# Transformer block: gated recurrence, attention, feed-forward, spatial gating, final norm

A Trainium2 kernel in raw Bass, and a series of changes to it. Each change is traced through the code, then its result is given.

Weights stream through a ring of four `raw` slots. The scalar engine rounds each slot into `w_hi`, the vector engine writes the rest into `w_lo`, and the tensor engine sums three products per tile into the two halves of `gp`, which `bank_free` counts as banks. Twelve matrix phases, `QF` to `Y_OUT`, run in order on the scalar, vector and tensor engines, and `evac` and `mid` callbacks empty the banks and interleave the recurrence, attention, norms and transposes. Many SBUF tensors share bytes through explicit offsets, for example in `shared` and `wide`. Ordering rests on semaphores: cumulative counts such as `op_ready` and `unit_used` order the engines among themselves, and `Chain.link` makes an engine wait for its own last instruction.

## The inputs

The reference program's inputs, by name, type and shape:

~~~text
x: float32 [1, 256, 2048]
w_in: float32 [1, 2048, 11264]
b_gate: float32 [1, 4096]
norm_mix: float32 [1, 2048]
norm_ffn: float32 [1, 2048]
hgrn_lb_logits: float32 [2, 1024]
hgrn_out_gain: float32 [1, 1024]
q_gain: float32 [1, 128]
k_gain: float32 [1, 128]
rel_bias: float32 [1, 8, 191]
w_proj_a: float32 [1, 1024, 2048]
w_proj_b: float32 [1, 1024, 2048]
w_out: float32 [1, 2048, 2048]
w_ffn_in: float32 [1, 2048, 11264]
w_ffn_out: float32 [1, 5632, 2048]
a_norm_2: float32 [1, 2048]
a_w_in_2: float32 [1, 2048, 12288]
a_v_gain_2: float32 [1, 4096]
a_w_s_2: float32 [1, 8, 128, 128]
a_b_s_2: float32 [1, 8, 128]
a_w_out_2: float32 [1, 4096, 2048]
b_norm_2: float32 [0, 2048]
b_w_in_2: float32 [0, 2048, 8192]
b_w_mix_2: float32 [0, 8, 512, 512]
b_w_out_2: float32 [0, 4096, 2048]
c_norm_2: float32 [0, 2048]
c_w_in_2: float32 [0, 2048, 8192]
c_w_mix_2: float32 [0, 4, 1024, 1024]
c_scale_2: float32 [0, 4096]
c_w_out_2: float32 [0, 4096, 2048]
final_norm_2: float32 [2048]
~~~

## The kernel

This version passes the check below. Parts that the changes do not touch are left out, as marked.

~~~python
from contextlib import ExitStack
import concourse.bass as bass
from concourse import mybir
ALU = mybir.AluOpType
ACT = mybir.ActivationFunctionType
F32 = mybir.dt.float32
F32R = mybir.dt.float32r
AX_X = mybir.AxisListType.X
P = 128
T = 256
TB = T // P
D = 2048
DT = D // P
H = 8
DH = 128
DM = H * DH
CHUNK = 64
N_REL = 191
REL_FUTURE = CHUNK - 1
FF = 5632
FT = FF // P
E2 = 4096
ET = E2 // P
G = 8
EPS = 1e-6
NEG = -3.0e38
LN_MIN = 2.0 ** -64
NB = 512
UK = 2
RING = 4
LEVELS = 8
MASKED = 7
EXT = 384
WARM = 8
# ... lines 35 to 42 left out
    def __init__(self, eng, sem):
        self.eng, self.sem, self.base, self.step, self.at = eng, sem, 0, 0, 0
    def value(self):
        return self.at + self.base if not self.step else self.step[0] * self.step[1] + (self.base + self.at)
    def link(self, instruction):
        instruction.then_inc(self.sem, 1)
        self.at += 1
        self.eng.wait_ge(self.sem, self.value())
    def enter(self, i, per):
        self.base, self.at, self.step = self.base + self.at, 0, (i, per)
    def leave(self, steps):
        assert self.at == self.step[1], (self.at, self.step[1])
        self.base, self.at, self.step = self.base + steps * self.step[1], 0, 0
def build(nc, x, w_in, b_gate, norm_mix, norm_ffn, lb_logits, out_gain, q_gain, k_gain, rel_bias,
# ... lines 57 to 59 left out
    with ctx:
        top = [(nc.sbuf_base + 63) // 64 * 64]
        def at(name, shape, offset, dt=F32):
            return nc.alloc_sbuf_tensor_at(name, [P] + shape, dt, offset=offset)
        def size(shape):
            n = 4
            for s in shape:
                n *= s
            return n
        def new(name, shape, dt=F32):
            offset = top[0]
            top[0] += (size(shape) + 31) // 32 * 32
            return at(name, shape, offset, dt)
        raw = new("raw", [RING, UK, NB])
        w_hi = new("w_hi", [RING, UK, NB], F32R)
        w_lo = new("w_lo", [RING, UK, NB], F32R)
        a_at = top[0]
        a_hi = new("a_hi", [DT, T], F32R)
        a_lo = new("a_lo", [DT, T], F32R)
        x_tok = new("x_tok", [TB, D])
        gain_fin = at("gain_fin", [1, D], a_at)
        shared = top[0]
        top[0] += 88 * 1024
        KB = 1024
        qf = at("qf", [2 * H, T], shared)
# ... lines 85 to 98 left out
        f_hi = at("f_hi", [T], shared + 80 * KB, F32R)
        f_lo = at("f_lo", [T], shared + 81 * KB, F32R)
        ff_hi = at("ff_hi", [FT, T], shared, F32R)
        ff_lo = at("ff_lo", [FT, T], shared + 44 * KB, F32R)
        v_g = at("v_g", [G, TB, NB], shared)
        y_lo = at("y_lo", [ET, T], shared, F32R)
        y_hi = at("y_hi", [ET, T], shared + 32 * KB, F32R)
        v_one = at("v_one", [TB, NB], shared + 64 * KB)
        u_act = at("u_act", [TB, NB], shared + 68 * KB)
        g_act = at("g_act", [TB, NB], shared + 72 * KB)
        y_one = at("y_one", [4, T], shared + 76 * KB)
        ws_t = at("ws_t", [TB, G, P], shared + 80 * KB)
        wide_at = top[0]
        wide = new("wide", [LEVELS, T])
        wide4 = wide[:].rearrange("p a t -> p (a t)")
        silu_g = wide4[:, 0:TB * NB].rearrange("p (b n) -> p b n", b=TB)
        ff_tok = wide4[:, TB * NB:2 * TB * NB].rearrange("p (b n) -> p b n", b=TB)
        ws_raw = at("ws_raw", [G, P], wide_at + 4 * KB)
        bs_all = at("bs_all", [G, P], wide_at)
        scan_at = top[0]
        scan = new("scan", [T])
        part = at("part", [T], scan_at)
        ident = new("ident", [P])
        flip = new("flip", [P])
        ones = new("ones", [P])
        p_t = new("p_t", [3 * P])
        vec_rows = at("vec_rows", [2, P], top[0])
        p_n = new("p_n", [3 * P])
        v_head = new("v_head", [TB, DH])
        q_head = new("q_head", [T])
        hank = new("hank", [T])
        total_at = top[0]
        new("total", [T])
        vec = new("vec", [2, P])
        lbw = new("lbw", [8, H])
        ident_r = new("ident_r", [H], F32R)
        small = new("small", [64])
        assert top[0] <= nc.sbuf_usable_end, top[0]
        ext_sb = p_t[0:H, 0:EXT]
        decay = [wide, wide_b]
        key_head = [q_head, hank]
        GAIN_MIX, GAIN_FFN, GAIN_A, B_GATE, V_GAIN, ROWS0 = 0, 16, 32, 48, 80, 112
        LB0, LB1, OUT_GAIN, Q_GAIN, K_GAIN, ROWS1 = 0, 8, 16, 24, 25, 26
        col = lambda c: vec[:, 0, c:c + 1]
        eps_c, gq_c = small[:, 0:1], small[:, 1:2]
        ssx, rx = small[:, 2:4], small[:, 4:6]
        mneg, psum_, rsum = small[:, 6:8], small[:, 8:10], small[:, 10:12]
        rv, rf = small[:, 12:14], small[:, 14:16]
        ssv = small[:, 16:32].rearrange("p (b g) -> p b g", b=TB)
        ssf = small[:, 32:40].rearrange("p (b g) -> p b g", b=TB)
        tot = small[:, 40:42]
        mpos = small[:, 42:44]
        r_tok = small[:, 44:46]
        pick = small[:, 46:46 + 2 * H - 1]
        r_x = at("r_x", [1, T], total_at)
        gp = ctx.enter_context(nc.psum_tensor("gp", [P, 2, 2, NB], F32))
        mx = ctx.enter_context(nc.psum_tensor("mx", [P, 4, NB], F32))
        turn_a, turn_b = mx[:, 2:4].rearrange("p a n -> p (a n)"), mx[:, 2:4].rearrange("p a (c t) -> p (a c) t", c=2)
        ext = nc.dram_tensor("ext", [H, EXT], F32, kind="Internal").ap()
        hankel = nc.dram_tensor("hankel", [H, P, T], F32, kind="Internal").ap()
        def sem(name):
            return ctx.enter_context(nc.semaphore(name))
        raw_in = [sem(f"raw_in{s}") for s in range(RING)]
        hi_ready = sem("hi_ready")
        lo_ready = sem("lo_ready")
        unit_used = sem("unit_used")
        bank_free = [sem(f"bank_free{i}") for i in range(2)]
        op_hi = sem("op_hi")
        op_ready = sem("op_ready")
        tile_turned = sem("tile_turned")
        tile_hi = sem("tile_hi")
        w_ready = sem("w_ready")
        y_ready = sem("y_ready")
        scale_ready = sem("scale_ready")
        x_in = [sem(f"x_in{q}") for q in range(4)]
        warm = sem("warm")
        vec_in = sem("vec_in")
        rel_in = sem("rel_in")
        ext_made = sem("ext_made")
        ext_out = sem("ext_out")
        hankel_out = sem("hankel_out")
        consts = sem("consts")
        gp_self = sem("gp_self")
        gain_mix_in = sem("gain_mix_in")
        x_rooted = sem("x_rooted")
        x_inverse = sem("x_inverse")
        x_spread = sem("x_spread")
        gates_ready = sem("gates_ready")
        act_self = sem("act_self")
        dve_self = sem("dve_self")
        turned = sem("turned")
        turned_out = sem("turned_out")
        vec_t = sem("vec_t")
        vec_ready = sem("vec_ready")
        lb_exp = sem("lb_exp")
        lb_max = sem("lb_max")
        sums = sem("sums")
        sums2 = sem("sums2")
        rstd_ready = sem("rstd_ready")
        evac_v = sem("evac_v")
        sig_ready = sem("sig_ready")
        silu_ready = sem("silu_ready")
        pre_ready = sem("pre_ready")
# ... lines 202 to 225 left out
        ws_in = sem("ws_in")
        bs_in = sem("bs_in")
        ws_turned = sem("ws_turned")
        ws_ready = sem("ws_ready")
# ... lines 230 to 240 left out
        S = [
# ... lines 242 to 254 left out
        QF, IV, GQK, GATES, PROJ_A, PROJ_B, OUT, FFN_IN, FFN_OUT, V_IN, UG_IN, Y_OUT = range(len(S))
# ... lines 256 to 259 left out
        OPS = {QF: DT, PROJ_A: H, PROJ_B: H, OUT: DT, FFN_IN: DT, FFN_OUT: FT, V_IN: DT, Y_OUT: ET}
        ALONE = (QF, FFN_IN, FFN_OUT, V_IN, Y_OUT)
# ... lines 262 to 267 left out
        def freed(k, i):
            return i + (block0[k] // 2 + 1)
        def after(k, i, units):
            return i * S[k].pair + (unit0[k] + units)
        block = ctx.enter_context(nc.Block())
        @block.sync
        def _(sp):
            def load_x(q):
                cols = slice(q * NB, (q + 1) * NB)
                for b in range(TB):
                    sp.dma_start(x_tok[:, b, cols], x[b * P:(b + 1) * P, cols]).then_inc(x_in[q], 16)
            load_x(0)
            def load(k, i):
# ... lines 281 to 299 left out
            for c in range(2):
                half = slice(c * D // 2, (c + 1) * D // 2)
                for b, rows in ((1, rows_v), (0, rows_a)):
                    sp.wait_ge(rows, c + 1)
                    sp.dma_start(out[b * P:(b + 1) * P, half], x_tok[:, b, half]).then_inc(out_done, 16)
            sp.wait_ge(out_done, 16 * 2 * TB)
        @block.gpsimd
        def _(pool):
# ... lines 308 to 323 left out
            for l in range(MASKED - 1):
# ... lines 325 to 327 left out
                own.link(pool.affine_select(out=half, in_=half, compare_op=ALU.is_ge, fill=0.0, base=0,
                                            pattern=[[-2 * w, P // (2 * w)], [0, w]], channel_multiplier=1))
                pool.affine_select(out=half, in_=half, compare_op=ALU.is_ge, fill=0.0, base=w - 1,
                                   pattern=[[2 * w, P // (2 * w)], [0, w]],
                                   channel_multiplier=-1).then_inc(consts, 1)
# ... lines 333 to 347 left out
            def head_values(h, which):
                pool.wait_ge(pv_done, h + (H * which + 1))
                pool.tensor_copy(v_head[:], val[:, which, :, bass.ds(h * DH, DH)]).then_inc(v_ready, 1)
# ... lines 351 to 355 left out
                weigh(i * 2 + 1, 1)
                head_values(i * 2 + 1, 0)
                weigh(i * 2 + 2, 0)
                head_values(i * 2 + 2, 0)
            weigh(H - 1, 1)
            head_values(H - 1, 0)
            pool.wait_ge(sig_ready, 3)
            pool.tensor_tensor(keys[:], keys[:], g_a[:, 0], ALU.mult).then_inc(silu_ready, 1)
            pool.wait_ge(prod_done, 3 * H + 1)
            pool.wait_ge(hankel_out, 16)
            with pool.Fori(0, H) as h:
                pool.wait_ge(s_done, h + 1)
                pool.dma_start(hank[:], hankel[bass.ds(h, 1)].rearrange("a p t -> p (a t)")).then_inc(hank_in, 16)
                pool.wait_ge(qk_normed, 1)
                pool.tensor_copy(q_head[:], g_a[:, 1, bass.ds(h, 1)].rearrange("p a t -> p (a t)")).then_inc(head_ready, 1)
                head_values(h, 1)
            pool.wait_ge(op_ready, op0[V_IN] + DT)
            pool.dma_start(ws_raw[:], a_w_s.rearrange("g p q -> p g q")).then_inc(ws_in, 16)
            pool.wait_ge(sums, 1)
            pool.dma_start(bs_all[:].rearrange("p g n -> p (g n)"), a_b_s.partition_broadcast(P)).then_inc(bs_in, 16)
            with pool.Fori(0, G) as g:
                pool.wait_ge(sv_done, g + 1)
                pool.tensor_copy(v_one[:], v_g[:, bass.ds(g, 1)].rearrange("p a b n -> p (a b) n")).then_inc(v_one_in, 1)
            pool.wait_ge(unit_used, unit0[Y_OUT])
            pool.dma_start(gain_fin[:, 0], final_norm.partition_broadcast(P)).then_inc(gain_in, 16)
        @block.scalar
        def _(act):
            own = Chain(act, act_self)
            def split(slot, use, used):
                act.wait_ge(raw_in[slot], use)
                if used is not None:
                    act.wait_ge(unit_used, used)
                act.activation(w_hi[:, slot], raw[:, slot], ACT.Copy).then_inc(hi_ready, 1)
            def step(k, i, evac, last=False, mid=None):
                s = S[k]
                for j in range(s.pair):
                    if not (last and j >= s.pair - RING):
                        n = unit0[k] + RING + j
                        split(j % RING, i * (16 * s.pair // RING) + 16 * (n // RING + 1),
                              after(k, i, j + 1))
                    if j % s.units == s.units - 1:
                        b = j // s.units
                        act.wait_ge(unit_used, after(k, i, j + 1))
                        evac(i, b)
                    if mid is not None:
                        mid(i, j)
            def run(k, evac, per=0, final=False, mid=None, begin=0, end=None):
# ... lines 403 to 410 left out
                if final:
                    step(k, steps, evac, last=True, mid=mid)
            def none(i, b):
                pass
            act.dma_start(vec_rows[0:DT, 0], norm_mix.rearrange("(r n) -> r n", n=P)).then_inc(gain_mix_in, 16)
            act.wait_ge(warm, 1)
            act.activation(small[:, 62:63], eps_c, ACT.Copy)
            act.wait_ge(vec_ready, 1)
            def x_hi(g):
                act.wait_ge(turned, g + 1)
                for m in (2 * g, 2 * g + 1):
                    ins = act.activation(a_hi[:, m], mx[:, g % 4, (m % 2) * T:(m % 2 + 1) * T], ACT.Copy, scale=col(GAIN_MIX + m))
                ins.then_inc(turned_out, 1)
            for g in range(0, RING, 2):
                x_hi(g)
                x_hi(g + 1)
                split(g, 16, None)
                split(g + 1, 16, None)
            act.sem_inc(o_copied, 1)
            act.sem_inc(exp_done, 1)
            def rms(dst, src, dim):
                return act.activation(dst, src, ACT.Sqrt, scale=1.0 / dim, bias=eps_c[0:dst.shape[0]])
            def x_root(i, j):
                if j < 2:
                    x_hi(2 * j + 4)
                    x_hi(2 * j + 5)
                if j in (2, 3):
                    own.link(act.activation(wide4, x_tok[:, j - 2], ACT.Square, accum_out=ssx[:, j - 2:j - 1]))
                if j == 4:
                    rms(rx, ssx, D).then_inc(x_rooted, 1)
                if j == 5:
                    act.wait_ge(lb_max, 1)
                    act.activation(lbw[:, 2:4], lbw[:, 2:4], ACT.Exp).then_inc(lb_exp, 1)
            run(QF, none, mid=x_root, end=1)
            run(QF, none, begin=1)
            act.wait_ge(x_inverse, 1)
            def copied(k):
                for b in range(2):
                    act.wait_ge(bank_free[b], 1 + block0[k + 1] // 2)
            def decay_exp(h, buf):
                act.wait_ge(z_ready, h + 1)
                act.activation(decay[buf][:], decay[buf][:], ACT.Exp).then_inc(e_ready, 1)
            def hgrn_first(i, j):
                if j == 0:
                    copied(QF)
                    act.activation(wide[:], q_a, ACT.Sigmoid).then_inc(sig_ready, 1)
                if j == 1:
# ... lines 458 to 463 left out
            def val_out(i, b):
                for t in range(TB):
                    ins = act.activation(val[:, bass.ds(i, 1), t, b * NB:(b + 1) * NB].rearrange("p a n -> p (a n)"), gp[:, b, t],
                                         ACT.Copy, scale=rx[:, t:t + 1])
                ins.then_inc(bank_free[b], 1)
            run(IV, val_out, mid=hgrn_first, end=1)
            run(IV, val_out, begin=1)
            def cross_copy(h):
                act.wait_ge(prod_done, h * 3 + 4)
                act.wait_ge(pv_done, h + 1)
                act.activation(p_t[:, P:2 * P], mx[:, 3, 0:P], ACT.Copy).then_inc(cross_copied, 1)
# ... lines 475 to 484 left out
            def gate_sigmoid(i, tile0):
                for m in range(4):
                    one = gates[:, bass.ds(tile0 + m, 1)]
                    ins = act.activation(one, one, ACT.Sigmoid, bias=vec[:, 0, bass.ds(tile0 + (B_GATE + m), 1)])
                ins.then_inc(gates_ready, 1)
            def gates_before(i, half):
                act.wait_ge(bank_free[half], i + (block0[GATES] // 2 + 1))
                gate_sigmoid(i, i * 8 + (4 * half - 8))
            def squares(r):
                if r:
                    act.wait_ge(ms_done, r)
                act.activation(wide[:], (q_a, q_b, k_b)[r], ACT.Square).then_inc(sq_ready, 1)
            def hgrn_end(i, j):
                hgrn(i + 3, j)
# ... lines 499 to 516 left out
            def attention(i, j):
                h, u = (i - 2) * 4 + j // 4, j % 4
                if u == 0:
                    act.wait_ge(max_done, h + 1)
                    act.activation(p_n[:, 0:P], mx[:, 0, 0:P], ACT.Exp, bias=mneg[:, 0:1], accum_out=psum_[:, 0:1])
                    act.activation(p_n[:, P:3 * P], mx[:, 0, P:3 * P], ACT.Exp, bias=mneg[:, 1:2],
                                   accum_out=psum_[:, 1:2]).then_inc(exp_done, 1)
                if j in (1, 9):
                    gates_before(i, j // 8)
# ... lines 526 to 538 left out
            def last_gates(i, j):
                if j == 2:
                    for b in range(2):
                        act.wait_ge(bank_free[b], block0[GATES] // 2 + 1 + S[GATES].steps)
                    gate_sigmoid(i, i * 4 + (2 * DT - 8))
            run(PROJ_A, none, mid=last_gates)
            def merged(i, b):
                act.wait_ge(evac_v, i * 2 + (b + 1))
                act.activation(m_hi[:, bass.ds(i * 8 + 4 * b, 4)], gates[:, bass.ds(i * 8 + 4 * b, 4)], ACT.Copy).then_inc(op_hi, 4)
# ... lines 548 to 556 left out
            def stat_hi(n, turn, gain):
                act.wait_ge(tile_turned, turn + n + 1)
                for m in range(4):
                    ins = act.activation(a_hi[:, 4 * n + m], turn_b[:, m], ACT.Copy, scale=col(gain + 4 * n + m))
                ins.then_inc(tile_hi, 1)
            def residual(k, turn, gain):
                def evac(i, b):
                    if (i, b) != (1, 1):
                        squared(k, i, b)
                def mid(i, j):
                    units = S[k].units
                    if j % units == 1 and (i, j) != (0, 1):
                        stat_hi(2 * i + j // units - 1, turn, gain)
                return evac, mid
            def norm_root(i, j):
                if j == 4:
                    act.wait_ge(sums2, 1)
                    rms(r_tok, tot, D).then_inc(rstd_ready, 1)
# ... lines 575 to 583 left out
            def ff_split(i):
                act.wait_ge(tile_turned, i + (TURN_FF + 1))
                act.activation(ff_hi[:, bass.ds(i * 4, 4)].rearrange("p a t -> p (a t)"), turn_a, ACT.Copy).then_inc(tile_hi, 1)
# ... lines 587 to 594 left out
            def ffn_mid(i, j):
                if j == 1:
                    ff_split(i - 1)
# ... lines 598 to 600 left out
            def fo_first(i, j):
                if j == 1:
                    ff_split(S[FFN_IN].steps - 1)
                fo_hi(i, j)
# ... lines 605 to 631 left out
            def ug(i, b):
                if b == 0:
                    act.wait_ge(tile_turned, i + TURN_Y)
                    for t in range(TB):
                        ins = act.activation(u_act[:, t], gp[:, 0, t], ACT.Gelu_apprx_tanh, scale=r_tok[:, t:t + 1])
                else:
                    act.wait_ge(w_ready, i + 1)
                    for t in range(TB):
                        ins = act.activation(g_act[:, t], gp[:, 1, t], ACT.Silu, scale=r_tok[:, t:t + 1])
                ins.then_inc(bank_free[b], 1)
            def y_split(i):
                act.wait_ge(y_ready, i + 1)
                act.activation(y_hi[:, bass.ds(i * 4, 4)], y_one[:], ACT.Copy).then_inc(tile_hi, 1)
            def ug_mid(i, j):
                if j == 3:
                    y_split(i - 1)
            run(UG_IN, ug, end=1)
            run(UG_IN, ug, mid=ug_mid, begin=1)
            def y_last(i, j):
                if (i, j) == (0, 3):
                    y_split(G - 1)
                if (i, j) == (1, 20):
                    act.activation(mpos[:, 0:1], eps_c, ACT.Sqrt)
# ... lines 655 to 665 left out
            for c in range(2):
                half = x_tok[:, 0, c * D // 2:(c + 1) * D // 2]
                act.activation(half, half, ACT.Copy, scale=rf[:, 0:1]).then_inc(rows_a, 1)
        @block.vector
        def _(dve):
            own = Chain(dve, dve_self)
            def split(slot, n):
                dve.wait_ge(hi_ready, n)
                dve.tensor_tensor(w_lo[:, slot], raw[:, slot], w_hi[:, slot], ALU.subtract).then_inc(lo_ready, 1)
            def step(k, i, evac, last=False, mid=None):
                s = S[k]
                for j in range(s.pair):
                    if not (last and j >= s.pair - RING):
                        split(j % RING, after(k, i, RING + j + 1))
                    if j % s.units == s.units - 1:
                        b = j // s.units
                        dve.wait_ge(unit_used, after(k, i, j + 1))
                        evac(i, b)
                    if mid is not None:
                        mid(i, j)
# ... lines 686 to 696 left out
            def none(i, b):
                pass
            dve.memset(small[:, 0:1], EPS).then_inc(warm, 1)
            dve.memset(ones[:], 1.0).then_inc(warm, 1)
            dve.memset(gp[:, 0, 0, 0:1], 0.0).then_inc(bank_free[0], 1)
            dve.memset(gp[:, 1, 0, 0:1], 0.0).then_inc(bank_free[1], 1)
# ... lines 703 to 707 left out
            def x_lo(g):
                dve.wait_ge(turned_out, g + 1)
                for m in (2 * g, 2 * g + 1):
                    ins = dve.scalar_tensor_tensor(out=a_lo[:, m], in0=mx[:, g % 4, (m % 2) * T:(m % 2 + 1) * T],
                                                   scalar=col(GAIN_MIX + m), in1=a_hi[:, m].bitcast(F32), op0=ALU.mult, op1=ALU.subtract)
                ins.then_inc(op_ready, 2)
            for g in range(0, RING, 2):
                x_lo(g)
                x_lo(g + 1)
                split(g, g + 1)
                split(g + 1, g + 2)
            dve.sem_inc(p_ready, 1)
            dve.sem_inc(sv_used, 1)
            dve.sem_inc(w_ready, 1)
            def scaled(dst, b, factors):
                dve.tensor_tensor(dst, gp[:, b].rearrange("p a (c t) -> p (a c) t", c=2), factors[:].broadcast_to([P, 4, T]),
                                  ALU.mult).then_inc(bank_free[b], 1)
            def channel_vectors():
                dve.wait_ge(rel_in, 16)
                dve.tensor_copy(ext_sb[:, 0:REL_FUTURE + 1], ext_sb[:, REL_FUTURE + 1:REL_FUTURE + 2].broadcast_to([H, REL_FUTURE + 1]))
                e = REL_FUTURE + 1 + N_REL
                dve.tensor_copy(ext_sb[:, e:EXT], ext_sb[:, e - 1:e].broadcast_to([H, EXT - e])).then_inc(ext_made, 1)
                dve.wait_ge(vec_t, 2)
                dve.tensor_copy(vec[:, 0, DT:ROWS0], gp[:, 1, 0, DT:ROWS0])
                own.link(dve.tensor_copy(vec[:, 1, 0:ROWS1], gp[:, 1, 1, 0:ROWS1]))
                own.link(dve.tensor_scalar(gq_c, vec[:, 1, Q_GAIN:Q_GAIN + 1], DH ** -0.5, None, ALU.mult))
                dve.sem_inc(vec_ready, 1)
                own.link(dve.tensor_copy(ident_r[:], ident[:, 0:H]))
                l0, l1 = vec[:, 1, LB0:LB0 + H], vec[:, 1, LB1:LB1 + H]
                own.link(dve.tensor_tensor(lbw[:, 0], l0, l1, ALU.max))
                dve.tensor_tensor(lbw[:, 2], l0, lbw[:, 0], ALU.subtract)
                dve.tensor_tensor(lbw[:, 3], l1, lbw[:, 0], ALU.subtract).then_inc(lb_max, 1)
            def bounds():
                dve.wait_ge(lb_exp, 1)
                own.link(dve.tensor_tensor(lbw[:, 0], lbw[:, 2], lbw[:, 3], ALU.add))
                own.link(dve.reciprocal(lbw[:, 1], lbw[:, 0]))
                own.link(dve.tensor_tensor(lbw[:, 4], lbw[:, 2], lbw[:, 1], ALU.mult))
                own.link(dve.tensor_scalar(lbw[:, 5], lbw[:, 4], -1.0, 1.0, ALU.mult, ALU.add))
            def x_inverse_(i, j):
                if j < 2:
                    x_lo(2 * j + 4)
                    x_lo(2 * j + 5)
                if j == 2:
                    channel_vectors()
                if j == 6:
                    bounds()
                if j == 5:
                    dve.wait_ge(x_rooted, 1)
                    own.link(dve.reciprocal(rx, rx))
                    own.link(dve.tensor_scalar(mpos, ssx, 1.0 / D, EPS, ALU.mult, ALU.add))
                    own.link(dve.tensor_tensor(mneg, rx, rx, ALU.mult))
                    own.link(dve.tensor_tensor(mneg, mneg, mpos, ALU.mult))
                    own.link(dve.tensor_scalar(mneg, mneg, -0.5, 1.5, ALU.mult, ALU.add))
                    own.link(dve.tensor_tensor(rx, rx, mneg, ALU.mult))
                    for b in range(TB):
                        ins = dve.tensor_scalar(scan[:, b * P:(b + 1) * P], ident[:], rx[:, b:b + 1], None, ALU.mult)
                    ins.then_inc(x_inverse, 1)
                if j == 6:
                    dve.wait_ge(x_spread, 1)
                    own.link(dve.tensor_copy(r_x[:, 0], mx[:, 2, 0:T]))
            def qf_out(i, b):
                scaled(qf[:, bass.ds(i * 8 + 4 * b, 4)], b, r_x)
            run(QF, qf_out, mid=x_inverse_, end=1)
            run(QF, qf_out, begin=1)
            def decays(h, buf, part_):
# ... lines 773 to 785 left out
                if part_ == 1:
                    z, c1, c2, c3 = out_[:, LEVELS - 1], CHUNK, 2 * CHUNK, 3 * CHUNK
                    dve.tensor_scalar(z[:, c1:c2], scan[:, c1:c2], scan[:, c2 - 1:c2], -1.0, ALU.subtract, ALU.mult)
                    dve.tensor_copy(z[:, c2:c3], scan[:, c2:c3])
                    dve.tensor_scalar(z[:, c3:T], scan[:, c3:T], scan[:, c3 - 1:c3], None, ALU.add)
                    own.link(dve.tensor_scalar(z[:, 0:c1], scan[:, 0:c1], scan[:, c1 - 1:c1], -1.0, ALU.subtract, ALU.mult))
                    dve.tensor_scalar(z[:, 0:c1], z[:, 0:c1], scan[:, c2 - 1:c2], None, ALU.add).then_inc(z_ready, 1)
            def sums_within(h):
                lf = f_a[:, bass.ds(h, 1)].rearrange("p a t -> p (a t)")
                for c in range(T // CHUNK):
                    c0, c1 = c * CHUNK, (c + 1) * CHUNK
                    ins = dve.tensor_tensor_scan(scan[:, c0:c1], ones[:, 0:CHUNK], lf[:, c0:c1], 0.0, ALU.mult, ALU.add)
                own.link(ins)
            def scores(h, b):
# ... lines 800 to 806 left out
                dve.tensor_tensor(dst[0:CHUNK, CHUNK:P], dst[0:CHUNK, CHUNK:P],
                                  part8[0:CHUNK, MASKED * P:MASKED * P + CHUNK], ALU.add).then_inc(p_ready, 1)
            def hgrn_first(i, j):
                if j == 1:
# ... lines 811 to 835 left out
            def gqk_out(i, b):
                scaled(g_a[:, bass.ds(i, 1), 4 * b:4 * b + 4].rearrange("p a c t -> p (a c) t"), b, r_x)
            run(GQK, gqk_out, per=12, mid=hgrn)
            def hgrn_end(i, j):
                hgrn(i + 3, j)
            def norms(i, j):
# ... lines 842 to 864 left out
                if j == 13:
                    dve.wait_ge(op_hi, hi0[PROJ_A] + H)
                    dve.tensor_tensor(ya_lo[:], q_a, ya_hi[:].bitcast(F32), ALU.subtract).then_inc(op_ready, H)
            def attention(i, j):
                h, u = (i - 2) * 4 + j // 4, j % 4
# ... lines 870 to 882 left out
            def gate_out(i, b):
                scaled(gates[:, bass.ds(i * 8 + 4 * b, 4)], b, r_x)
# ... lines 885 to 887 left out
            for c in range(2):
                dve.wait_ge(op_hi, hi0[PROJ_B] + 4 * c + 4)
                dve.tensor_tensor(a_lo[:, 4 * c:4 * c + 4], q_b[:, 4 * c:4 * c + 4], a_hi[:, 4 * c:4 * c + 4].bitcast(F32),
                                  ALU.subtract).then_inc(op_ready, 4)
            def proj_a(i, b):
                g4 = gates[:, bass.ds(i * 8 + 4 * b, 4)].rearrange("p (a c) t -> p a (c t)", a=2)
                dve.tensor_tensor(g4, gp[:, b], g4, ALU.mult).then_inc(bank_free[b], 1)
            def proj_b(i, b):
# ... lines 896 to 902 left out
                four = bass.ds(i * 8 + 4 * b, 4)
                dve.tensor_tensor(m_lo[:, four], gates[:, four], m_hi[:, four].bitcast(F32), ALU.subtract).then_inc(op_ready, 4)
            dve.wait_ge(gates_ready, 2 * S[GATES].steps - 2)
            run(PROJ_A, proj_a)
            dve.wait_ge(gates_ready, 2 * S[GATES].steps)
            run(PROJ_B, proj_b, per=4)
            def stat_lo(n, turn, gain):
                dve.wait_ge(tile_hi, turn + n + 1)
                for m in range(4):
                    one = 4 * n + m
                    ins = dve.scalar_tensor_tensor(out=a_lo[:, one], in0=turn_b[:, m], scalar=col(gain + one),
                                                   in1=a_hi[:, one].bitcast(F32), op0=ALU.mult, op1=ALU.subtract)
                ins.then_inc(op_ready, 4)
            def residual(k, turn, gain):
                def evac(i, b):
# ... lines 918 to 922 left out
                def mid(i, j):
                    units = S[k].units
                    if j % units == 2 and (i, j) != (0, 2):
                        stat_lo(2 * i + j // units - 1, turn, gain)
                return evac, mid
            def mean_square(r):
                dve.wait_ge(sq_ready, 4 + r)
                own.link(dve.tensor_reduce(tot, ssf, AX_X, ALU.add))
                dve.sem_inc(sums2, 1)
            def token_scale(r):
                dve.wait_ge(rstd_ready, 4 + r)
                dve.reciprocal(r_tok, r_tok).then_inc(scale_ready, 1)
# ... lines 935 to 945 left out
            def ff_rest(i):
                dve.wait_ge(tile_hi, i + (TURN_FF + 1))
                four = bass.ds(i * 4, 4)
                dve.tensor_tensor(ff_lo[:, four].rearrange("p a t -> p (a t)"), turn_a,
                                  ff_hi[:, four].rearrange("p a t -> p (a t)").bitcast(F32), ALU.subtract).then_inc(op_ready, 4)
            def ffn_first(i, j):
                if j == 2:
# ... lines 953 to 957 left out
            def ffn_mid(i, j):
                if j == 2:
                    ff_rest(i - 1)
# ... lines 961 to 963 left out
            def fo_first(i, j):
                if j == 2:
                    ff_rest(S[FFN_IN].steps - 1)
                fo_lo(i, j)
# ... lines 968 to 974 left out
                if j == 5:
                    token_scale(1)
            run(V_IN, none, mid=v_first, end=1)
            run(V_IN, none, begin=1)
            dve.wait_ge(sums, 1)
            own.link(dve.tensor_reduce(tot, ssv, AX_X, ALU.add))
            dve.sem_inc(sums2, 1)
            dve.wait_ge(rstd_ready, 6)
            own.link(dve.reciprocal(rv, rv))
            dve.wait_ge(ws_turned, 1)
            dve.wait_ge(bs_in, 16)
            for t in range(TB):
                ins = dve.tensor_scalar(ws_t[:, t].rearrange("p g n -> p (g n)"),
                                        mx[:, 0:2].rearrange("p a n -> p (a n)"), rv[:, t:t + 1], None, ALU.mult)
            ins.then_inc(ws_ready, 1)
            def ug(i, b):
                if b == 0:
                    dve.wait_ge(sv_done, i + 2)
                    dve.wait_ge(op_ready, i * 4 + op0[Y_OUT])
                    for c in range(4):
                        ins = dve.scalar_tensor_tensor(
                            out=y_one[:, c].rearrange("p (b t) -> p b t", b=TB),
                            in0=mx[:, c // 2, (c % 2) * T:(c % 2 + 1) * T].rearrange("p (b t) -> p b t", b=TB),
                            scalar=vec[:, 0, bass.ds(i * 4 + (V_GAIN + c), 1)],
                            in1=bs_all[:, bass.ds(i, 1)].broadcast_to([P, TB, P]), op0=ALU.mult, op1=ALU.add)
                    ins.then_inc(sv_used, 1)
                else:
                    dve.wait_ge(bank_free[1], freed(UG_IN, i + 1))
                    dve.tensor_tensor(u_act[:], u_act[:], g_act[:], ALU.mult).then_inc(w_ready, 1)
            def y_mix(i):
                dve.wait_ge(sv_used, i + 2)
                dve.wait_ge(tile_turned, i + (TURN_Y + 1))
                dve.tensor_tensor(y_one[:], turn_b, y_one[:], ALU.mult).then_inc(y_ready, 1)
            def y_rest(i):
                dve.wait_ge(tile_hi, i + (TURN_Y + 1))
                four = bass.ds(i * 4, 4)
                dve.tensor_tensor(y_lo[:, four], y_one[:], y_hi[:, four].bitcast(F32), ALU.subtract).then_inc(op_ready, 4)
            def ug_mid(i, j):
                if j == 2:
# ... lines 1014 to 1018 left out
            def fin(i, b):
                for t in range(TB):
                    xf = x_tok[:, t, (2 * i + b) * NB:(2 * i + b + 1) * NB]
                    own.link(dve.tensor_tensor(xf, gp[:, b, t], xf, ALU.add))
                    dve.sem_inc(evac_v, 1)
                dve.sem_inc(bank_free[b], 1)
            def times_gain(n):
                dve.wait_ge(fin_squared, n + 1)
                cols = slice(n * NB, (n + 1) * NB)
                return dve.tensor_tensor(x_tok[:, :, cols], x_tok[:, :, cols], gain_fin[:, :, cols].broadcast_to([P, TB, NB]), ALU.mult)
            def fin_gain(i, j):
                if (i, j) == (0, 2):
# ... lines 1031 to 1044 left out
            own.link(dve.reciprocal(rf, rf))
            dve.sem_inc(scale_ready, 1)
            for c in range(2):
                half = x_tok[:, 1, c * D // 2:(c + 1) * D // 2]
                dve.tensor_scalar(half, half, rf[:, 1:2], None, ALU.mult).then_inc(rows_v, 1)
        @block.tensor
        def _(pe):
            def unit(k, i, j):
# ... lines 1053 to 1056 left out
                for kk in range(UK):
# ... lines 1058 to 1060 left out
                    for m in range(4 if s.form == "T" else 2):
                        for p, (wp, ap) in enumerate(((w_hi, hi), (w_hi, lo), (w_lo, hi))):
# ... lines 1063 to 1066 left out
                            else:
                                out_ = gp[:, b, m, :]
                                stat, mov = ap[:, t, m * P:(m + 1) * P], wp[:, slot, kk, :]
                                start = first and p == 0
                            ins = pe.matmul(out_, stat, mov, start=start, stop=last and p == 2, skip_group_check=True)
                ins.then_inc(unit_used, 1)
            def step(k, i, mid):
                s = S[k]
                for j in range(s.pair):
                    if j % s.units == 0:
                        b = j // s.units
                        pe.wait_ge(bank_free[b], i + (block0[k] // 2 + 1))
                    if k in OPS:
                        pe.wait_ge(op_ready, op0[k] + (j % s.units + 1) * UK)
                    unit(k, i, j)
                    if mid is not None:
                        mid(i, j)
            def run(k, mid=None, begin=0, end=None):
                end = S[k].steps if end is None else end
                if end - begin == 1:
                    step(k, begin, mid)
                    return
                with pe.Fori(begin, end) as i:
                    step(k, i, mid)
            pe.wait_ge(warm, 2)
            for w in range(WARM):
                pe.matmul(mx[:, 3, 0:P], ones[:], ones[:], start=True, stop=True, skip_group_check=True)
            pe.wait_ge(consts, 2)
            pe.wait_ge(bank_free[1], 1)
            pe.wait_ge(gain_mix_in, 16)
            pe.transpose(gp[:, 1, 0, 0:DT], vec_rows[0:DT, 0], ident[0:DT, 0:DT]).then_inc(vec_t, 1)
            def turn_in(q):
                pe.wait_ge(x_in[q], 16 * TB)
                for g in (2 * q, 2 * q + 1):
                    if g >= 4:
                        pe.wait_ge(op_ready, 2 * (g - 3))
                    for b in range(TB):
                        for m in (2 * g, 2 * g + 1):
                            ins = pe.transpose(mx[:, g % 4, (m % 2) * T + b * P:(m % 2) * T + (b + 1) * P],
                                               x_tok[:, b, m * P:(m + 1) * P], ident[:])
                    ins.then_inc(turned, 1)
            def turn_vectors():
                pe.wait_ge(vec_in, 16 * 8)
                pe.wait_ge(vec_ready, 1)
                pe.transpose(gp[:, 1, 0, 0:ROWS0], vec_rows[0:ROWS0, 0], ident[0:ROWS0, 0:ROWS0])
                pe.transpose(gp[:, 1, 1, 0:ROWS1], vec_rows[0:ROWS1, 1], ident[0:ROWS1, 0:ROWS1]).then_inc(vec_t, 1)
            turn_in(0)
            for credit in (prod_done, pv_done, s_done, sv_done):
                pe.sem_inc(credit, 1)
            def x_spread_(i, j):
                if j == 0:
# ... lines 1118 to 1122 left out
                if j == 6:
                    pe.wait_ge(x_inverse, 1)
                    pe.matmul(mx[:, 2, 0:T], ones[:], scan[:], start=True, stop=True, skip_group_check=True).then_inc(x_spread, 1)
                if j == 6:
                    pe.wait_ge(vec_ready, 2)
# ... lines 1128 to 1130 left out
            def level_products(h, b, buf):
                tb = slice(b * P, (b + 1) * P)
                if b == 0:
                    pe.wait_ge(qk_ready, h + 1)
                pe.wait_ge(p_ready, h * 2 + (b + 1))
                part8 = mx[:, 0:2].rearrange("p a n -> p (a n)")
                pe.matmul(part8[:, 0:P], key_head[buf][:, tb], q_a[:, bass.ds(h, 1), tb].rearrange("p a t -> p (a t)"),
                          start=True, stop=True, skip_group_check=True)
                for l in range(MASKED - 1):
                    pe.matmul(part8[:, (l + 1) * P:(l + 2) * P], decay[buf][:, l, tb], decay[buf][:, l, tb],
                              start=True, stop=True, skip_group_check=True)
                c0 = b * P
                pe.matmul(part8[0:CHUNK, MASKED * P:MASKED * P + CHUNK], decay[buf][:, LEVELS - 2, c0:c0 + CHUNK],
                          decay[buf][:, LEVELS - 2, c0 + CHUNK:c0 + P], start=True, stop=True,
                          skip_group_check=True).then_inc(prod_done, 1)
            def values(h):
                pe.wait_ge(v_ready, h + 1)
                pe.wait_ge(o_copied, h + 1)
                pe.matmul(mx[:, 3, T:2 * T], v_head[:, 0], p_t[:, 0:T], start=True, stop=False, skip_group_check=True)
                pe.matmul(mx[:, 3, T + P:2 * T], v_head[:, 1], p_t[:, T:3 * P], start=False, stop=True,
                          skip_group_check=True).then_inc(pv_done, 1)
            def hgrn(i, j):
                h, u, b = i * 2 + j // 8, j % 8, j // 8
                if u == 1:
                    level_products(h, 0, b)
                if u == 4:
                    level_products(h, 1, b)
                    pe.wait_ge(o_copied, h + 1)
                    pe.matmul(mx[:, 3, 0:P], decay[b][:, LEVELS - 1, 0:P], decay[b][:, LEVELS - 1, P:T], start=True,
                              stop=True, skip_group_check=True).then_inc(prod_done, 1)
                if u == 7:
                    pe.wait_ge(p_ready, h * 2 + 3)
# ... lines 1163 to 1165 left out
            def hgrn_end(i, j):
                hgrn(i + 3, j)
# ... lines 1168 to 1186 left out
            def attention(i, j):
                h, u = (i - 2) * 4 + j // 4, j % 4
                if u == 0:
# ... lines 1190 to 1200 left out
                    pe.matmul(s_[:, P:3 * P], q_head[:, P:T], kh, start=False, stop=True,
                              skip_group_check=True).then_inc(s_done, 1)
                if u == 2:
                    pe.wait_ge(pn_ready, h + 1)
# ... lines 1205 to 1215 left out
            def turn(src, done):
                pe.wait_ge(op_ready, done)
                for m in range(4):
                    for t in range(TB):
                        ins = pe.transpose(turn_b[:, m, t * P:(t + 1) * P], src(t, m), ident[:])
                ins.then_inc(tile_turned, 1)
            def turn_x(k, i, b, done):
                pe.wait_ge(bank_free[b], freed(k, i + 1))
                n = 2 * i + b
                turn(lambda t, m: x_tok[:, t, n * NB + m * P:n * NB + (m + 1) * P], done + 4 * n)
            def turn_ff(i):
                pe.wait_ge(bank_free[1], freed(FFN_IN, i + 1))
                turn(lambda t, m: ff_tok[:, t, m * P:(m + 1) * P], i * 4 + op0[FFN_OUT])
            def turn_w(i):
                pe.wait_ge(w_ready, i + 2)
                turn(lambda t, m: u_act[:, t, m * P:(m + 1) * P], i * 4 + op0[Y_OUT])
# ... lines 1232 to 1238 left out
            def ffn_first(i, j):
                if j == 1:
                    turn_x(OUT, 1, 1, op0[FFN_IN])
            def ffn_turn(i, j):
                if j == 1:
                    turn_ff(i - 1)
# ... lines 1245 to 1278 left out
            def mix_turn(g, j):
                if j == 1:
                    turn_w(g - 1)
                mix(g, j)
            run(UG_IN, mid=mix, end=1)
            run(UG_IN, mid=mix_turn, begin=1)
            def w_last(i, j):
                if j == 1:
                    turn_w(G - 1)
            run(Y_OUT, mid=w_last, end=1)
            run(Y_OUT, begin=1)
def kernel(**inputs):
# ... lines 1291 to 1295 left out
    def given(name):
        a = np.ascontiguousarray(inputs[name])
        arrays[name + "_in"] = a
        return nc.dram_tensor(name + "_in", a.shape, F32, kind="ExternalInput").ap()
    one = lambda name: given(name)[0]
    out = nc.dram_tensor("result", [1, T, D], F32, kind="ExternalOutput").ap()
# ... lines 1302 to 1309 left out
~~~

## The check

Each version is built for the chip and then run in the instruction-level simulator with its race detector on. The run must end, and the outputs must be finite and agree with the reference within bounds. A version can fail by a data race (a PSUM bank conflict among them), a semaphore race, a deadlock, NaN or inf, wrong values, a read of memory that it has not written, or a refusal by the build. The simulator fills memory that was never written with NaN and refuses most reads of bytes that still belong to an earlier tile.

## Change 1, to the kernel above

~~~diff
--- before.py
+++ after.py
@@ -180,6 +180,8 @@
         consts = sem("consts")
         gp_self = sem("gp_self")
         gain_mix_in = sem("gain_mix_in")
+        x_squared = sem("x_squared")
+        x_summed = sem("x_summed")
         x_rooted = sem("x_rooted")
         x_inverse = sem("x_inverse")
         x_spread = sem("x_spread")
@@ -371,7 +373,6 @@
                 head_values(h, 1)
             pool.wait_ge(op_ready, op0[V_IN] + DT)
             pool.dma_start(ws_raw[:], a_w_s.rearrange("g p q -> p g q")).then_inc(ws_in, 16)
-            pool.wait_ge(sums, 1)
             pool.dma_start(bs_all[:].rearrange("p g n -> p (g n)"), a_b_s.partition_broadcast(P)).then_inc(bs_in, 16)
             with pool.Fori(0, G) as g:
                 pool.wait_ge(sv_done, g + 1)
~~~

The change declares two semaphores, `x_squared` and `x_summed`, that nothing uses, and drops the Pool queue's wait on `sums` before the `bs_all` load. Two things are to be checked: whether every earlier access to the bytes of `wide` under `bs_all` is ordered before that load, and whether the first copy from `v_g` into `v_one` still follows the writes of `v_g`.

`bs_all` takes the first 4096 of the 8192 bytes of `wide`, and `ws_raw` takes the rest. Both loads now follow `pool.wait_ge(op_ready, op0[V_IN] + DT)` with no wait between them. Whether the scalar engine's V_IN callbacks use `wide` stands in lines left out, so the first point stays open here. Neither load writes a byte of `v_g` or `v_one`, and the copy that follows them can be traced.

That copy runs at g = 0 behind `pool.wait_ge(sv_done, g + 1)`, a count of 1. The tensor engine hands out this 1 near its start, in `for credit in (prod_done, pv_done, s_done, sv_done)`. No line between the loads and the copy waits for anything else, so the copy is gated only by the 16 operand tiles of V_IN. On the tensor engine unit j waits for `op0[k] + (j % s.units + 1) * UK`, so the eighth unit of the first V_IN block waits for the same 16. Its bank is emptied only after `unit_used` has counted that unit.

The copy may thus read group 0 of `v_g` before it is made. `v_g` begins at `shared`, where `ff_hi` holds 45056 bytes, so the read meets bytes that still belong to `ff_hi`.

Verdict: it reads memory that it has not written, or goes out of bounds.

Result: the version read memory that it had not written, or went out of bounds.

~~~text
RuntimeError: Attempt to read data for sbuf tensor v_g_72 (id: 29) accessed memory that's potentially conflicting with
  - ff_hi_70 (line 63, 
~~~

## Change 2, to the kernel above

~~~diff
--- before.py
+++ after.py
@@ -114,7 +114,6 @@
         silu_g = wide4[:, 0:TB * NB].rearrange("p (b n) -> p b n", b=TB)
         ff_tok = wide4[:, TB * NB:2 * TB * NB].rearrange("p (b n) -> p b n", b=TB)
         ws_raw = at("ws_raw", [G, P], wide_at + 4 * KB)
-        bs_all = at("bs_all", [G, P], wide_at)
         scan_at = top[0]
         scan = new("scan", [T])
         part = at("part", [T], scan_at)
@@ -123,6 +122,7 @@
         ones = new("ones", [P])
         p_t = new("p_t", [3 * P])
         vec_rows = at("vec_rows", [2, P], top[0])
+        bs_all = at("bs_all", [G, P], top[0])
         p_n = new("p_n", [3 * P])
         v_head = new("v_head", [TB, DH])
         q_head = new("q_head", [T])
@@ -148,6 +148,7 @@
         ssf = small[:, 32:40].rearrange("p (b g) -> p b g", b=TB)
         tot = small[:, 40:42]
         mpos = small[:, 42:44]
+        ssx2 = small[:, 16:20].rearrange("p (b c) -> p b c", b=TB)
         r_tok = small[:, 44:46]
         pick = small[:, 46:46 + 2 * H - 1]
         r_x = at("r_x", [1, T], total_at)
@@ -180,6 +181,8 @@
         consts = sem("consts")
         gp_self = sem("gp_self")
         gain_mix_in = sem("gain_mix_in")
+        x_squared = sem("x_squared")
+        x_summed = sem("x_summed")
         x_rooted = sem("x_rooted")
         x_inverse = sem("x_inverse")
         x_spread = sem("x_spread")
@@ -371,7 +374,6 @@
                 head_values(h, 1)
             pool.wait_ge(op_ready, op0[V_IN] + DT)
             pool.dma_start(ws_raw[:], a_w_s.rearrange("g p q -> p g q")).then_inc(ws_in, 16)
-            pool.wait_ge(sums, 1)
             pool.dma_start(bs_all[:].rearrange("p g n -> p (g n)"), a_b_s.partition_broadcast(P)).then_inc(bs_in, 16)
             with pool.Fori(0, G) as g:
                 pool.wait_ge(sv_done, g + 1)
@@ -430,13 +432,22 @@
             act.sem_inc(exp_done, 1)
             def rms(dst, src, dim):
                 return act.activation(dst, src, ACT.Sqrt, scale=1.0 / dim, bias=eps_c[0:dst.shape[0]])
+            def x_squares(c):
+                half = slice(c * D // 2, (c + 1) * D // 2)
+                for b in range(TB):
+                    ins = act.activation(wide4[:, b * D // 2:(b + 1) * D // 2], x_tok[:, b, half], ACT.Square,
+                                         accum_out=ssx2[:, b, c:c + 1])
+                ins.then_inc(x_squared, 1)
             def x_root(i, j):
+                if j == 0:
+                    x_squares(0)
                 if j < 2:
                     x_hi(2 * j + 4)
                     x_hi(2 * j + 5)
-                if j in (2, 3):
-                    own.link(act.activation(wide4, x_tok[:, j - 2], ACT.Square, accum_out=ssx[:, j - 2:j - 1]))
-                if j == 4:
+                if j == 1:
+                    x_squares(1)
+                if j == 2:
+                    act.wait_ge(x_summed, 1)
                     rms(rx, ssx, D).then_inc(x_rooted, 1)
                 if j == 5:
                     act.wait_ge(lb_max, 1)
@@ -747,11 +758,14 @@
                 if j < 2:
                     x_lo(2 * j + 4)
                     x_lo(2 * j + 5)
-                if j == 2:
+                if j == 1:
+                    dve.wait_ge(x_squared, 2)
+                    dve.tensor_reduce(ssx, ssx2, AX_X, ALU.add).then_inc(x_summed, 1)
+                if j == 4:
                     channel_vectors()
-                if j == 6:
+                if j == 7:
                     bounds()
-                if j == 5:
+                if j == 3:
                     dve.wait_ge(x_rooted, 1)
                     own.link(dve.reciprocal(rx, rx))
                     own.link(dve.tensor_scalar(mpos, ssx, 1.0 / D, EPS, ALU.mult, ALU.add))
~~~

The change moves `bs_all` onto `p_n` and its neighbours, drops Pool's wait on `sums`, computes the squares of `x_tok` by halves into `ssx2`, and reorders the vector steps. Two things are to be checked: whether `x_squared` reaching 2 covers every write of `ssx2` that the reduction reads, and whether Pool's first read of `v_g` is ordered after its writes.

Each `x_squares` call issues two activations and puts one increment on the second. The Trainium skill's page "PSUM — Partial Sum Buffer" says such an increment fires on completion and that ScalarE's queue is strict FIFO. Count 2 comes with the fourth activation, so the four sums precede the reduction.

At g = 0 Pool's copy from `v_g` waits for `sv_done` of 1, a credit given near the start. With `sums` gone it can precede the V_IN products. That is a fault, but it lies in the V_IN phase.

An earlier one is met in QF. The output `wide4[:, b * D // 2:(b + 1) * D // 2]` does not depend on c, so the b = 0 activation of `x_squares(1)` rewrites elements 0 to 1023 of `wide`. The only waiter on `x_squared` is the vector engine, for 2. Between the calls the scalar engine waits for `turned` of 8, which needs `x_in[3]` and `op_ready` of 8 from `x_lo(3)`, and, in `split`, for `raw_in[1]` and the second unit. None of these waits for a square of `x_squares(0)`. The two writes are unordered: a data race. The squares are scratch, so a chip's sums would not suffer.

Verdict: it fails with a data race.

Result: the version failed with a data race.

~~~text
RaceCondition: Single-core race (core 0)
WRITE(wide_80) without proper synchronization with prior op WRITE(wide_80) which is Activation instruction #16, but this WRITE is only synchronized with Activation instructions through #14.
Prior Instruction I-2297 : ACT Activation out=[dt.float32@wide_80_set:[[2048, 128], [1, 1024]], dt.float32@small_98_set+16:[[64, 128], [1, 1]]] in=[dt.float32@x_tok_54_set:[[4096, 128], [1, 1024]], 0, 1, 0] func=ActivationFunctionType.Square 
Current Instruction I-2314 : ACT Activation out=[dt.float32@wide_80_set:[[2048, 128], [1, 1024]], dt.float32@small_98_set+17:[[64, 128], [1, 1]]] in=[dt.float32@x_tok_54_set+1024:[[4096, 128], [1, 1024]], 0, 1, 0] func=ActivationFunctionType.Square 
~~~

## Change 3, to the kernel above

~~~diff
--- before.py
+++ after.py
@@ -990,7 +990,6 @@
             def ug(i, b):
                 if b == 0:
                     dve.wait_ge(sv_done, i + 2)
-                    dve.wait_ge(op_ready, i * 4 + op0[Y_OUT])
                     for c in range(4):
                         ins = dve.scalar_tensor_tensor(
                             out=y_one[:, c].rearrange("p (b t) -> p b t", b=TB),
@@ -1088,9 +1087,6 @@
                     return
                 with pe.Fori(begin, end) as i:
                     step(k, i, mid)
-            pe.wait_ge(warm, 2)
-            for w in range(WARM):
-                pe.matmul(mx[:, 3, 0:P], ones[:], ones[:], start=True, stop=True, skip_group_check=True)
             pe.wait_ge(consts, 2)
             pe.wait_ge(bank_free[1], 1)
             pe.wait_ge(gain_mix_in, 16)
~~~

The change removes the vector engine's wait on `op_ready` in `ug` and the tensor engine's wait on `warm` with its warm-up matmuls. Two things are to be checked: whether every read of `y_one` for the previous group is ordered before `ug` overwrites it, and whether the tensor engine's first remaining read of `ones` is ordered after the memset.

`y_one` holds one group. `ug(i, 0)` overwrites it, and `y_rest(i - 1)` reads it to form `y_lo`, reporting completion by `then_inc(op_ready, 4)`. The removed wait, `i * 4 + op0[Y_OUT]`, was the count at which `y_rest` of groups 0 to i - 1 had completed. What is left in `ug` is `dve.wait_ge(sv_done, i + 2)`, a count of the tensor engine's products.

The other waits on that count do not cover it. `y_mix(i - 1)` waits for `turn_w(i - 1)`, which waits for `(i - 1) * 4 + op0[Y_OUT]` and so covers `y_rest` only through group i - 2. `turn_w(i)` covers group i - 1, but it is called in step i + 1. At i = 1 the vector engine writes `y_one` with its own read for group 0 not known to be complete. Queue order is not a completion wait, so this is a data race on `y_one`.

The printed read of `ones` in `x_spread_` waits for `x_inverse`, which the vector engine raises after the memset and a chain of `own.link` steps. That place holds.

Verdict: it fails with a data race.

Result: the version failed with a data race.

~~~text
RaceCondition: Single-core race (core 0)
WRITE(y_one_78) without proper synchronization with prior op READ(y_one_78) which is DVE instruction #1090, but this WRITE is only synchronized with DVE instructions through #1088.
Prior Instruction I-6299 : DVE TensorTensor out=[dt.float32r@y_lo_73_set:R[DVE_tmp_6310][[8192, 128], [1, 1024]]] in=[dt.float32@y_one_78_set:[[1024, 128], [1, 1024]], dt.float32@y_hi_74_set:R[DVE_tmp_6308][[8192, 128], [1, 1024]]] op=AluOpType.subtract  update:S[op_ready]+=4
[cut]
~~~

## Change 4, to the kernel above

~~~diff
--- before.py
+++ after.py
@@ -114,7 +114,6 @@
         silu_g = wide4[:, 0:TB * NB].rearrange("p (b n) -> p b n", b=TB)
         ff_tok = wide4[:, TB * NB:2 * TB * NB].rearrange("p (b n) -> p b n", b=TB)
         ws_raw = at("ws_raw", [G, P], wide_at + 4 * KB)
-        bs_all = at("bs_all", [G, P], wide_at)
         scan_at = top[0]
         scan = new("scan", [T])
         part = at("part", [T], scan_at)
@@ -123,6 +122,7 @@
         ones = new("ones", [P])
         p_t = new("p_t", [3 * P])
         vec_rows = at("vec_rows", [2, P], top[0])
+        bs_all = at("bs_all", [G, P], top[0])
         p_n = new("p_n", [3 * P])
         v_head = new("v_head", [TB, DH])
         q_head = new("q_head", [T])
@@ -148,6 +148,7 @@
         ssf = small[:, 32:40].rearrange("p (b g) -> p b g", b=TB)
         tot = small[:, 40:42]
         mpos = small[:, 42:44]
+        ssx2 = small[:, 16:20].rearrange("p (b c) -> p b c", b=TB)
         r_tok = small[:, 44:46]
         pick = small[:, 46:46 + 2 * H - 1]
         r_x = at("r_x", [1, T], total_at)
@@ -180,6 +181,8 @@
         consts = sem("consts")
         gp_self = sem("gp_self")
         gain_mix_in = sem("gain_mix_in")
+        x_squared = sem("x_squared")
+        x_summed = sem("x_summed")
         x_rooted = sem("x_rooted")
         x_inverse = sem("x_inverse")
         x_spread = sem("x_spread")
@@ -430,13 +433,22 @@
             act.sem_inc(exp_done, 1)
             def rms(dst, src, dim):
                 return act.activation(dst, src, ACT.Sqrt, scale=1.0 / dim, bias=eps_c[0:dst.shape[0]])
+            def x_squares(c):
+                half = slice(c * D // 2, (c + 1) * D // 2)
+                for b in range(TB):
+                    own.link(act.activation(wide4[:, b * D // 2:(b + 1) * D // 2], x_tok[:, b, half], ACT.Square,
+                                            accum_out=ssx2[:, b, c:c + 1]))
+                act.sem_inc(x_squared, 1)
             def x_root(i, j):
+                if j == 0:
+                    x_squares(0)
                 if j < 2:
                     x_hi(2 * j + 4)
                     x_hi(2 * j + 5)
-                if j in (2, 3):
-                    own.link(act.activation(wide4, x_tok[:, j - 2], ACT.Square, accum_out=ssx[:, j - 2:j - 1]))
-                if j == 4:
+                if j == 1:
+                    x_squares(1)
+                if j == 2:
+                    act.wait_ge(x_summed, 1)
                     rms(rx, ssx, D).then_inc(x_rooted, 1)
                 if j == 5:
                     act.wait_ge(lb_max, 1)
@@ -747,11 +759,14 @@
                 if j < 2:
                     x_lo(2 * j + 4)
                     x_lo(2 * j + 5)
-                if j == 2:
+                if j == 1:
+                    dve.wait_ge(x_squared, 2)
+                    dve.tensor_reduce(ssx, ssx2, AX_X, ALU.add).then_inc(x_summed, 1)
+                if j == 4:
                     channel_vectors()
-                if j == 6:
+                if j == 7:
                     bounds()
-                if j == 5:
+                if j == 3:
                     dve.wait_ge(x_rooted, 1)
                     own.link(dve.reciprocal(rx, rx))
                     own.link(dve.tensor_scalar(mpos, ssx, 1.0 / D, EPS, ALU.mult, ALU.add))
~~~

The change moves `bs_all` onto `p_n` and its neighbours, computes the squares of `x_tok` by halves into `ssx2`, and reorders the vector steps. Two things are to be checked: whether all accesses to `p_n`, `v_head`, `q_head` and `hank` finish before `bs_all` is loaded, and whether the waits on `x_summed`, `x_rooted` and `lb_max` can all be met in the new order.

`bs_all` needs 4096 bytes: `p_n` 1536, `v_head` 1024, `q_head` 1024 and 512 of `hank`. `vec_rows`, which shares the first 1024, is done with in QF, where `channel_vectors` waits for `vec_t` of 2. The others serve the recurrence and attention, in phases ahead of PROJ_A. Pool's load waits for `op_ready` of `op0[V_IN] + DT`, whose last tiles come from `stat_lo` after `stat_hi` and the transposes of `x_tok`. The Trainium skill's page "TensorE: Matmul & The Clock Gate" has matmuls complete in program order, so the tensor engine's earlier reads are over; each phase's result also feeds the next. The bytes are free.

`x_squares(0)` follows `x_hi(3)`, hence `x_in[1]`; `x_squares(1)` follows `x_hi(7)`, hence `x_in[3]`. Each square is linked, so rewriting `wide4` is ordered. After `x_lo(7)` the vector engine waits for `x_squared` of 2, which the scalar engine reaches with self-waits only. It then raises `x_summed`, taken at scalar j = 2; `x_rooted` follows and is taken at vector j = 3. `channel_vectors` at j = 4 raises `lb_max` for scalar j = 5, and its split needs only the scalar split of j = 4. `bounds` at j = 7 takes `lb_exp`. No wait closes a circle.

Verdict: it passes the check.

Result: the version passed the check.

## Change 5, on top of change 4

~~~diff
--- before.py
+++ after.py
@@ -374,8 +374,8 @@
                 head_values(h, 1)
             pool.wait_ge(op_ready, op0[V_IN] + DT)
             pool.dma_start(ws_raw[:], a_w_s.rearrange("g p q -> p g q")).then_inc(ws_in, 16)
+            pool.dma_start(bs_all[:].rearrange("p g n -> p (g n)"), a_b_s.partition_broadcast(P)).then_inc(bs_in, 16)
             pool.wait_ge(sums, 1)
-            pool.dma_start(bs_all[:].rearrange("p g n -> p (g n)"), a_b_s.partition_broadcast(P)).then_inc(bs_in, 16)
             with pool.Fori(0, G) as g:
                 pool.wait_ge(sv_done, g + 1)
                 pool.tensor_copy(v_one[:], v_g[:, bass.ds(g, 1)].rearrange("p a b n -> p (a b) n")).then_inc(v_one_in, 1)
@@ -436,9 +436,9 @@
             def x_squares(c):
                 half = slice(c * D // 2, (c + 1) * D // 2)
                 for b in range(TB):
-                    own.link(act.activation(wide4[:, b * D // 2:(b + 1) * D // 2], x_tok[:, b, half], ACT.Square,
-                                            accum_out=ssx2[:, b, c:c + 1]))
-                act.sem_inc(x_squared, 1)
+                    ins = act.activation(wide4[:, b * D // 2:(b + 1) * D // 2], x_tok[:, b, half], ACT.Square,
+                                         accum_out=ssx2[:, b, c:c + 1])
+                ins.then_inc(x_squared, 1)
             def x_root(i, j):
                 if j == 0:
                     x_squares(0)
~~~

The change issues the `bs_all` load before Pool's wait on `sums`, and replaces the chained squares in `x_squares` with one `x_squared` increment on the last activation. Two things are to be checked: whether the bytes under `bs_all` are free once `op_ready` admits the load, and whether each `x_squared` increment covers both activations' writes to `ssx2`.

`bs_all` covers 4096 bytes: `p_n`, `v_head`, `q_head` and 512 bytes of `hank`, all used in phases before PROJ_A. The load waits for `op0[V_IN] + DT` on `op_ready`, reached by `stat_lo` after transposes that the tensor engine runs behind its attention matmuls. Those bytes are free, and `pool.wait_ge(sums, 1)` still precedes the loop that reads `v_g`.

Each `x_squares` call writes two accumulators and increments `x_squared` on its second activation. In ScalarE's strict FIFO queue the count of 2 comes with the fourth, so `ssx2` is behind it.

The scalar engine's own rewrite of the elementwise output is not behind a wait on it. `x_squares(0)` writes elements 0 to 1023 of `wide` with b = 0, and `x_squares(1)` writes the same elements again. No link is left between them, and `x_squared` is awaited only by the vector engine, for both calls. In between, the scalar engine waits for `turned` of 8, which needs `x_in[3]` and `op_ready` of 8 from `x_lo(3)`, and, in `split`, for `raw_in[1]` and the second unit. None of these waits for a square of the first call. The second write of `wide` is unordered with the first: a data race. These values are scratch, so a chip's sums would be unharmed.

Verdict: it fails with a data race.

Result: the version failed with a data race.

~~~text
RaceCondition: Single-core race (core 0)
WRITE(wide_80) without proper synchronization with prior op WRITE(wide_80) which is Activation instruction #16, but this WRITE is only synchronized with Activation instructions through #14.
Prior Instruction I-2298 : ACT Activation out=[dt.float32@wide_80_set:[[2048, 128], [1, 1024]], dt.float32@small_98_set+16:[[64, 128], [1, 1]]] in=[dt.float32@x_tok_54_set:[[4096, 128], [1, 1024]], 0, 1, 0] func=ActivationFunctionType.Square 
Current Instruction I-2315 : ACT Activation out=[dt.float32@wide_80_set:[[2048, 128], [1, 1024]], dt.float32@small_98_set+17:[[64, 128], [1, 1]]] in=[dt.float32@x_tok_54_set+1024:[[4096, 128], [1, 1024]], 0, 1, 0] func=ActivationFunctionType.Square 
~~~
